# A change to a kernel

A Trainium2 kernel in raw Bass. Each change is traced through the code before it is run; then its result is given, and at the end why.

## The inputs

From the reference program:

~~~python
D_MODEL = 1024
BATCH = 1
SEQ = 1024
DEPTH = 1
CHUNK = 64
Q_BLOCK = 2 * CHUNK
D_MIX = D_MODEL
ATTN_HEADS = 8
HEAD_DIM = 64
D_ATTN = ATTN_HEADS * HEAD_DIM
D_CONV = D_MIX - D_ATTN
CONV_WIDTH = 3
N_EXPERTS = 32
TOP_K = 4
D_EXPERT = D_MODEL
SWIGLU_LIMIT = 7.0
SWIGLU_ALPHA = 1.702
MOE_BLOCK = 128
N_MOD = 6
EPS = 1e-6
SPLITS = (D_ATTN, 2 * D_ATTN, 3 * D_ATTN, 3 * D_ATTN + ATTN_HEADS,
          3 * D_ATTN + ATTN_HEADS + D_CONV, 3 * D_ATTN + ATTN_HEADS + 2 * D_CONV)
D_IN_PROJ = 3 * D_ATTN + ATTN_HEADS + 3 * D_CONV
kernel_name = "hybrid_fox_shortconv_moe_adaln"
_drawn_inputs = setup_inputs
def setup_inputs(seed: int = 0) -> dict:
    key = jax.random.key(seed)
    ks = jax.random.split(key, 20)
    L, D = DEPTH, D_MODEL
    nrm = jax.random.normal
    return {
        "x": nrm(ks[0], (BATCH, SEQ, D), jnp.float32),
        "c": nrm(ks[1], (BATCH, D), jnp.float32),
        "w_ada": nrm(ks[2], (L, D, N_MOD * D), jnp.float32) * (0.5 * D ** -0.5),
        "b_ada": nrm(ks[3], (L, N_MOD * D), jnp.float32) * 0.01,
        "norm1_w": 1.0 + 0.1 * nrm(ks[4], (L, D), jnp.float32),
        "w_in": nrm(ks[5], (L, D, D_IN_PROJ), jnp.float32) * D ** -0.5,
        "b_forget": 3.0 + 0.5 * nrm(ks[6], (L, ATTN_HEADS), jnp.float32),
        "q_norm_w": 1.0 + 0.1 * nrm(ks[7], (L, HEAD_DIM), jnp.float32),
        "k_norm_w": 1.0 + 0.1 * nrm(ks[8], (L, HEAD_DIM), jnp.float32),
        "conv_w": nrm(ks[9], (L, CONV_WIDTH, D_CONV), jnp.float32) * CONV_WIDTH ** -0.5,
        "attn_out_norm_w": 1.0 + 0.1 * nrm(ks[10], (L, D_ATTN), jnp.float32),
        "conv_out_norm_w": 1.0 + 0.1 * nrm(ks[11], (L, D_CONV), jnp.float32),
        "w_out": nrm(ks[12], (L, D_MIX, D), jnp.float32) * D_MIX ** -0.5,
        "norm2_w": 1.0 + 0.1 * nrm(ks[13], (L, D), jnp.float32),
        "w_router": nrm(ks[14], (L, D, N_EXPERTS), jnp.float32) * D ** -0.5,
        "b_router": nrm(ks[15], (L, N_EXPERTS), jnp.float32) * 0.01,
        "w_gate_up": nrm(ks[16], (L, N_EXPERTS, D, 2 * D_EXPERT), jnp.float32) * D ** -0.5,
        "b_gate_up": nrm(ks[17], (L, N_EXPERTS, 2 * D_EXPERT), jnp.float32) * 0.01,
        "w_down": nrm(ks[18], (L, N_EXPERTS, D_EXPERT, D), jnp.float32) * D_EXPERT ** -0.5,
        "b_down": nrm(ks[19], (L, N_EXPERTS, D), jnp.float32) * 0.01,
    }
def setup_inputs(seed=0):
    import zlib
    import numpy as np
    out = dict(_drawn_inputs(seed))
    spreads = {}
    factors = {'b_ada': 3.027,
     'q_norm_w': 3.563,
     'k_norm_w': 3.945,
     'b_router': 6.101,
     'b_gate_up': 29.273,
     'b_down': 35.677}
    for name, (base, spread) in spreads.items():
        noise = np.random.default_rng([zlib.crc32(name.encode()), seed]).standard_normal(out[name].shape)
        drawn = base * np.exp(spread * noise) if base else spread * noise
        out[name] = __import__('jax').numpy.asarray(drawn.astype(out[name].dtype))
    for name, factor in factors.items():
        out[name] = (out[name] * factor).astype(out[name].dtype)
    return out
~~~

## The kernel

This version passes the check below. Parts that the changes do not touch are left out, as marked.

~~~python
import math
from contextlib import ExitStack
import concourse.bass as bass
from concourse import mybir
ALU = mybir.AluOpType
ACT = mybir.ActivationFunctionType
AX_X = mybir.AxisListType.X
F32 = mybir.dt.float32
F32R = mybir.dt.float32r
BF16 = mybir.dt.bfloat16
I32 = mybir.dt.int32
U32 = mybir.dt.uint32
P = 128
EPS = 1e-6
NEG = -(2.0 ** 100)
class Chain:
    def __init__(self, eng, sem, start=0):
        self.eng, self.sem, self.start, self.n = eng, sem, start, 0
    def link(self, ins):
        ins.then_inc(self.sem, 1)
        self.n += 1
        self.eng.wait_ge(self.sem, self.start + self.n)
class Shared:
# ... lines 24 to 30 left out
    def settle(self, eng):
        eng.sem_inc(self.idle, 1)
# ... lines 33 to 35 left out
def shared(nc, ctx, a):
    s = Shared()
    s.T, s.D = a["x"].shape[1], a["x"].shape[2]
    s.NT, s.KT = s.T // P, s.D // P
    s.H, s.HD = a["b_forget"].shape[1], a["q_norm_w"].shape[1]
    s.DA, s.DC = s.H * s.HD, a["conv_w"].shape[2]
    s.CT = s.DC // P
    s.E, s.TOPK = a["w_gate_up"].shape[1], 4
# ... lines 44 to 46 left out
    def sb(name, shape, dt, stack=ctx):
        return stack.enter_context(nc.sbuf_tensor(name, shape, dt))
    s.sb = sb
# ... lines 50 to 58 left out
    s.list_d = dram("list_d", [s.E * s.T, 3], I32)
# ... lines 60 to 69 left out
    s.psum = ctx.enter_context(nc.psum_tensor("psum", [P, 8, 512], F32))
    return s
def project_block(nc, s, a):
    T, D, NT, KT, CT, H, HD, HALF = s.T, s.D, s.NT, s.KT, s.CT, s.H, s.HD, s.HALF
    SW = 256
    PIECE = 2
    NP = KT // PIECE
    psum = s.psum
# ... lines 78 to 82 left out
    for base, kind in ((0, "q"), (DA, "k")):
# ... lines 84 to 90 left out
    for j, (kind, col, w, t0) in enumerate(slabs):
# ... lines 92 to 103 left out
    with ExitStack() as ctx:
        def sb(name, shape, dt, stack=ctx):
            return stack.enter_context(nc.sbuf_tensor(name, shape, dt))
# ... lines 107 to 163 left out
        def store_q(eng, k):
            j, kind, _, h, tile = units[qk_units[k]]
# ... lines 166 to 175 left out
        def conv_square(eng, y):
            eng.wait_ge(csq_ok, y + 1)
            nc.tensor.matmul(psum[:, 6 + y % 2, :], chanmean[:, :], sq[y % 2][:, :], start=(y < 2),
                             stop=(y >= 2 * CT - 2), skip_group_check=True).then_inc(cms_mm, 1)
        def mod_columns(eng, r):
            eng.wait_ge(modrow_ok, r + 1)
            for q in range(SW // P):
                mm = nc.tensor.matmul(psum[:, 4, r * (SW // P) + q:r * (SW // P) + q + 1],
                                      mod_row[r % 2][:, q * P:(q + 1) * P], s.ones_row[:, 0:1],
                                      start=True, stop=True)
            mm.then_inc(cols_mm, 1)
        with nc.Block() as block:
            @block.sync
            def _(sp):
# ... lines 190 to 205 left out
            def _(pool):
# ... lines 207 to 215 left out
                for c, base in ((1, T), (2, s.TOPK * T)):
                    own.link(nc.gpsimd.iota(nolist[:, :, c:c + 1].rearrange("p (a n) c -> p a (n c)", n=P),
                                            pattern=[[0, s.E * T // P // P], [1, P]], base=base,
                                            channel_multiplier=0))
# ... lines 220 to 223 left out
                col = lambda v, n: v.rearrange("a (k p) -> p (a k)", p=n)
# ... lines 225 to 232 left out
                pool.dma_start(s.list_d.rearrange("(p n) a -> p n a", p=P), nolist[:, :, :]).then_inc(nolist_st, 16)
                for k, n in enumerate(qk_units):
# ... lines 235 to 237 left out
                    nc.gpsimd.tensor_tensor(sq[k % 2][:, :], qraw[k % 2][:, :], qraw[k % 2][:, :],
                                            ALU.mult).then_inc(sq_ok, 1)
# ... lines 240 to 243 left out
                for m, n in enumerate(v_units):
                    j, _, _, i, t0 = units[n]
# ... lines 246 to 260 left out
                for k in range(2 * CT):
# ... lines 262 to 265 left out
                    nc.gpsimd.tensor_tensor(sq[k % 2][:, :], s.convn[:, ct, h * HALF:(h + 1) * HALF],
                                            s.convn[:, ct, h * HALF:(h + 1) * HALF], ALU.mult).then_inc(csq_ok, 1)
# ... lines 268 to 273 left out
            def _(act):
# ... lines 275 to 349 left out
                for h in range(2):
                    act.wait_ge(cms_mm, 2 * CT - 1 + h)
                    root(NQK + h, 6)
            @block.vector
            def _(dve):
# ... lines 355 to 358 left out
                nc.vector.tensor_tensor(s.csilu[:, :], cT[:, :], ce[:, 0:KT], ALU.mult).then_inc(csilu_ok, 1)
                def xn(i):
# ... lines 361 to 363 left out
                    nc.vector.tensor_scalar(xin[:, i, :], xin[:, i, :], rs[:, NT + i:NT + i + 1], None,
                                            ALU.mult).then_inc(xnorm, 1)
# ... lines 366 to 368 left out
                for r in range(NADA):
# ... lines 370 to 372 left out
                    nc.vector.tensor_tensor(mod_row[r % 2][:, :], psum[0:1, r % 4, 0:SW],
                                            brow[:, r * SW:(r + 1) * SW], ALU.add).then_inc(modrow_ok, 1)
# ... lines 375 to 378 left out
                nc.vector.scalar_tensor_tensor(gain1[:, :], psum[:, 4, KT:2 * KT], 1.0, n1w[:, :],
                                               ALU.add, ALU.mult).then_inc(mod_ok, 1)
# ... lines 381 to 388 left out
                def h_lo(n):
                    u, kt = n // KT, n % KT
# ... lines 391 to 394 left out
                for u in range(2):
                    for kt in range(KT):
# ... lines 397 to 400 left out
                        nc.vector.tensor_scalar(h32[n % 2][:, :], psum[:, 5 + n % 3, :], gain1[:, kt:kt + 1],
                                                shift1[:, kt:kt + 1], ALU.mult, ALU.add).then_inc(h32_ok, 1)
# ... lines 403 to 406 left out
                def norm_qk(k):
# ... lines 408 to 413 left out
                    nc.vector.scalar_tensor_tensor(stage[k % 2][:, :], qraw[k % 2][:, :], qkw[:, w:w + 1],
                                                   rstd[k % 2][:, :], ALU.mult, ALU.mult).then_inc(qn_ok, 1)
                k = m = 0
                for n, (j, kind, ct, h, tile) in enumerate(units):
# ... lines 418 to 430 left out
                    elif kind == "f":
# ... lines 432 to 434 left out
                        nc.vector.tensor_scalar(fz[:, :], src[0:H, :], bf[:, 0:1], None, ALU.add).then_inc(fz_ok, 1)
# ... lines 436 to 470 left out
                dve.wait_ge(csq_ok, 2 * CT)
# ... lines 472 to 479 left out
            def _(pe):
                pe.wait_ge(csilu_ok, 1)
                pe.wait_ge(consts, 1)
                for r in range(NADA):
# ... lines 484 to 486 left out
                    for k in range(KT):
                        mm = nc.tensor.matmul(psum[0:1, r % 4, 0:SW], s.csilu[:, k:k + 1], raw[r % 2][:, k, :],
                                              start=(k == 0), stop=(k == KT - 1))
                    mm.then_inc(ada_mm, 1)
# ... lines 491 to 493 left out
                def turn_x(n):
                    u, kt = n // KT, n % KT
                    if n >= 3:
                        pe.wait_ge(h32_ok, n - 2)
                    for t in range(4):
                        mm = nc.tensor.transpose(psum[:, 5 + n % 3, t * P:(t + 1) * P],
                                                 xin[:, 4 * u + t, kt * P:(kt + 1) * P], s.ident[:, :])
                    mm.then_inc(hT_mm, 1)
# ... lines 502 to 507 left out
                for n, (j, kind, ct, h, tile) in enumerate(units):
# ... lines 509 to 517 left out
                    steps = [(x_, w_, kt) for kt in range(KT) for x_, w_ in ((hhi, whi), (hhi, wlo), (hlo, whi))]
                    for q, (hx, wx, kt) in enumerate(steps):
                        st, sp_ = q == 0, q == len(steps) - 1
                        if kind == "v":
                            mm = nc.tensor.matmul(psum[:, n % 4, 0:SW], hx[:, kt, h * P:(h + 1) * P],
                                                  wx[j % 2][:, kt, :], start=st, stop=sp_)
                        else:
                            mm = nc.tensor.matmul(psum[:, n % 4, :], wx[j % 2][:, kt, ct * P:(ct + 1) * P],
                                                  hx[:, kt, h * HALF:(h + 1) * HALF], start=st, stop=sp_)
                    mm.then_inc(unit_mm, 1)
# ... lines 528 to 538 left out
                conv_square(pe, 2 * CT - 1)
def attention_block(nc, s, a):
    T, D, NT, KT, H, HD = s.T, s.D, s.NT, s.KT, s.H, s.HD
    psum = s.psum
    QB = 4
    NU = H * NT // QB
    chunks = [(u, kt) for u in range(NU) for kt in range(QB * (u % 2 + 1))]
    NCH = len(chunks)
    BLOCKS = H * NT
    R = 4
    PW = 2048
    NPIECE = 4 * D // PW * KT
    TB, OB = 4, 7
    def first(c):
        u, kt = chunks[c]
        return max(0, kt - QB * (u % 2))
# ... lines 555 to 565 left out
    def copied(c):
        u, kt = chunks[c]
        return u - 1 if kt == 1 and u else None
    def finished(c):
        u, kt = chunks[c]
        return u - 1 if kt == 3 and u else None
# ... lines 572 to 578 left out
    with ExitStack() as ctx:
        def sb(name, shape, dt):
            return ctx.enter_context(nc.sbuf_tensor(name, shape, dt))
# ... lines 582 to 609 left out
        with nc.Block() as block:
            @block.sync
            def _(sp):
# ... lines 613 to 635 left out
            def _(pool):
# ... lines 637 to 639 left out
                nc.gpsimd.affine_select(out=mask32[:, :], in_=mask32[:, :], compare_op=ALU.is_ge, fill=-NEG, base=0,
                                        pattern=[[-1, P]], channel_multiplier=1).then_inc(mask_ok, 1)
# ... lines 642 to 649 left out
                for r in range(NPIECE):
# ... lines 651 to 653 left out
                    own.link(nc.gpsimd.tensor_tensor(wp[r % 2][:, :], wp[r % 2][:, :],
                                                     s.csilu[:, k:k + 1].broadcast_to([P, PW]), ALU.mult))
                    own.link(nc.gpsimd.tensor_tensor(s.modacc[:, cols], s.modacc[:, cols], wp[r % 2][:, :], ALU.add))
# ... lines 657 to 659 left out
            def _(act):
# ... lines 661 to 691 left out
            def _(dve):
# ... lines 693 to 703 left out
                def finish(u):
# ... lines 705 to 710 left out
                    nc.vector.tensor_tensor(s.attn[:, i0:i0 + QB, h * HD:(h + 1) * HD],
                                            psum[:, bank, 0:QB * HD].rearrange("p (a n) -> p a n", n=HD),
                                            rl[:, n0:n0 + QB].rearrange("p (a n) -> p a n", n=1)
                                            .broadcast_to([P, QB, HD]), ALU.mult).then_inc(o_ok, 1)
# ... lines 715 to 727 left out
            def _(pe):
# ... lines 729 to 733 left out
                def scores(n):
# ... lines 735 to 742 left out
                    for c0 in range(0, L, 512):
# ... lines 744 to 748 left out
                        mm = nc.tensor.matmul(to, q2[g][:, rows], k2[g][:, c0:c0 + w], start=False, stop=not diag)
                        if diag:
                            mm = nc.tensor.matmul(to[:, w - P:w], s.ident_r[:, :], s.mask[:, :],
                                                  start=False, stop=True)
                    mm.then_inc(s_mm, 1)
                def turn(c):
                    u, kt = chunks[c]
# ... lines 756 to 759 left out
                    for j in range(j0, QB):
                        mm = nc.tensor.transpose(psum[:, TB + r % 3, (j - j0) * P:(j - j0 + 1) * P],
                                                 probs(NT * h + QB * (u % 2) + j)[:, kt * P:(kt + 1) * P], s.ident[:, :])
                    mm.then_inc(pt_mm, 1)
                def values(c):
                    u, kt = chunks[c]
                    h, at = u // 2, first(c) * P
                    g = h % 2
                    if kt == 0:
# ... lines 769 to 772 left out
                    last = kt == QB * (u % 2 + 1) - 1
                    pe.wait_ge(ptlo_ok, c + 1)
                    for part in (pthi, ptlo):
                        mm = nc.tensor.matmul(psum[:, OB, at:QB * P], vhl[g][:, kt, :], part[c % R][:, 0:QB * P - at],
                                              start=(kt == 0 and part is pthi), stop=(last and part is ptlo),
                                              skip_group_check=True)
                    mm.then_inc(pv_mm, 1)
                def fold_out(u):
# ... lines 781 to 783 left out
                    for j in range(QB):
                        mm = nc.tensor.matmul(psum[:, TB + r % 3, j * HD:(j + 1) * HD], outT[u % 2][:, j * P:(j + 1) * P],
                                              fold[:, :], start=True, stop=True)
                    mm.then_inc(fold_mm, 1)
# ... lines 788 to 801 left out
def mixer_block(nc, s, a):
    T, D, NT, KT, CT, E, K4 = s.T, s.D, s.NT, s.KT, s.CT, s.E, s.TOPK
    psum = s.psum
    SL = 512
    NS = D // SL
    PIECE = 2
    NP = KT // PIECE
    with ExitStack() as ctx:
        def sb(name, shape, dt):
            return ctx.enter_context(nc.sbuf_tensor(name, shape, dt))
        sem = s.semaphores(nc)
        wraw = s.slab
        whi = [sb(f"c_whi{i}", [P, KT, SL], F32R) for i in range(NS)]
        wlo = [sb(f"c_wlo{i}", [P, KT, SL], F32R) for i in range(NS)]
# ... lines 816 to 825 left out
        cthi = [sb(f"c_cthi{i}", [P, CT, P], F32R) for i in range(2)]
        ctlo = [sb(f"c_ctlo{i}", [P, CT, P], F32R) for i in range(2)]
# ... lines 828 to 830 left out
        st = [sb(f"c_st{i}", [P, 8], F32) for i in range(2)]
        lg = sb("c_lg", [P, E], F32)
        top, topi = sb("c_top", [P, 8], F32), sb("c_topi", [P, 8], U32)
        topf, topsum = sb("c_topf", [P, K4], F32), sb("c_topsum", [P, 2 * NT], F32)
        hot, hotpos = sb("c_hot", [P, K4, E], F32), sb("c_hotpos", [P, K4, E], F32)
        pos, slotf = sb("c_pos", [P, E], F32), sb("c_slotf", [P, 2 * K4], F32)
        sel = [sb(f"c_sel{i}", [P, E], BF16) for i in range(2)]
# ... lines 838 to 846 stand in the diff
        whi_ok, wlo_ok = sem("c_whi_ok"), sem("c_wlo_ok")
        consts, pool_own = sem("c_consts"), sem("c_pool_own")
        bc_mm, bc_ok, gain_ok = sem("c_bc_mm"), sem("c_bc_ok"), sem("c_gain_ok")
        assq, an_ok, at_mm, athi_ok, at_ok = sem("c_assq"), sem("c_an_ok"), sem("c_at_mm"), sem("c_athi_ok"), sem("c_at_ok")
        y_mm, x1_ok, ssq2, xn2_ok = sem("c_y_mm"), sem("c_x1_ok"), sem("c_ssq2"), sem("c_xn2_ok")
        x1_st, xn_st = [sem(f"c_x1_st{i}") for i in range(2)], [sem(f"c_xn_st{i}") for i in range(2)]
        h2_mm, h2_ok, lg_mm, sel_ok, pos_mm, slot_ok = (sem("c_" + n) for n in (
            "h2_mm", "h2_ok", "lg_mm", "sel_ok", "pos_mm", "slot_ok"))
        list_st = [sem(f"c_list_st{i}") for i in range(2)]
        cnt_mm, dve_own = sem("c_cnt_mm"), sem("c_dve_own")
# ... lines 857 to 870 stand in the diff
        def past(t, n):
            return not isinstance(t, int) or t >= n
        with nc.Block() as block:
            @block.sync
            def _(sp):
                for dst, src in ((n2bc[:, :], a["norm2_w"].broadcast_to([P, D])),
                                 (awbc[:, :], a["attn_out_norm_w"].broadcast_to([P, s.DA])),
# ... lines 878 to 880 left out
                for j in range(1, NS):
# ... lines 882 to 884 left out
                def step(t, b):
                    i, b = t + 1, 1 - b
                    if not there(i):
                        return
                    if past(i, 2):
                        sp.wait_ge(xn2_ok, i - 1)
                        s.settle(sp)
                        sp.wait_ge(x1_st[b], 8 * (i - b))
                    sp.dma_start(xt[b][:, :], a["x"][0, bass.ds(i * P, P), :]).then_inc(x_in[b], 16)
                steps(sp, step)
                sp.wait_ge(wlo_ok, NP * NS)
# ... lines 896 to 900 left out
                sp.dma_start(s.topw_d[0:T * K4, :].rearrange("(t p r) a -> p t (r a)", p=P, r=K4),
# ... lines 902 to 905 left out
            def _(pool):
                own = Chain(pool, pool_own)
                ones32, tri32 = dump[:, 0:P], dump[:, P:2 * P]
                own.link(nc.gpsimd.memset(dump[:, 0:2 * P], 1.0))
                own.link(nc.gpsimd.affine_select(out=tri32, in_=tri32, compare_op=ALU.is_gt, fill=0.0, base=0,
                                                 pattern=[[1, P]], channel_multiplier=-1))
                own.link(nc.gpsimd.tensor_copy(tri[:, :], tri32))
                own.link(nc.gpsimd.tensor_copy(ones_bf[:, :], ones32))
# ... lines 914 to 933 stand in the diff
            def _(act):
                def split(j):
                    if j:
                        act.wait_ge(w_in, 16 * j)
                    for q in range(NP):
                        part = slice(PIECE * q, PIECE * (q + 1))
                        nc.scalar.activation(whi[j][:, part, :], wraw[:, part, :], ACT.Copy).then_inc(whi_ok, 1)
# ... lines 941 to 946 left out
                def mean_square(i, b):
                    if past(i, 1):
                        act.wait_ge(assq, i)
                    nc.scalar.activation(adump[:, :], s.attn[:, bass.ds(i, 1), :].rearrange("p a n -> p (a n)"),
# ... lines 951 to 954 left out
                    nc.scalar.activation(cthi[b][:, :, :], s.convn[:, :, bass.ds(i * P, P)], ACT.Copy).then_inc(athi_ok, 1)
                def attention_hi(i, b):
                    act.wait_ge(at_mm, i + 1)
                    nc.scalar.activation(athi[b][:, :], psum[:, 4, :], ACT.Copy).then_inc(athi_ok, 1)
                def h2(i, b):
                    act.wait_ge(xn2_ok, i + 1)
                    act.dma_start(s.xn_d[bass.ds(i * P, P), :], xn2[b][:, :]).then_inc(xn_st[b], 16)
# ... lines 962 to 964 left out
                def x1_square(i, b):
                    act.wait_ge(x1_ok, i + 1)
                    act.dma_start(s.acc_d[bass.ds(i * P, P), :], xt[b][:, :]).then_inc(x1_st[b], 16)
                    if past(i, 1):
                        act.wait_ge(ssq2, i)
                    nc.scalar.activation(dump[:, :], xt[b][:, :], ACT.Square, accum_out=st[b][:, 3:4]).then_inc(ssq2, 1)
                    act.wait_ge(ssq2, i + 1)
                    nc.scalar.activation(st[b][:, 4:5], st[b][:, 3:4], ACT.Sqrt, bias=s.eps[:, :],
                                         scale=1.0 / D).then_inc(xrs_ok, 1)
# ... lines 974 to 988 stand in the diff
                    act.wait_ge(xn_st[b], 16 * NT // 2)
            @block.vector
            def _(dve):
                for j in range(NS):
                    for q in range(NP):
                        part = slice(PIECE * q, PIECE * (q + 1))
                        dve.wait_ge(whi_ok, NP * j + q + 1)
                        nc.vector.tensor_tensor(wlo[j][:, part, :], wraw[:, part, :],
                                                whi[j][:, part, :].bitcast(F32), ALU.subtract).then_inc(wlo_ok, 1)
                    if j == 0:
# ... lines 999 to 1001 left out
                        nc.vector.scalar_tensor_tensor(gain2[:, :], psum[:, 6:8, :].rearrange("p b n -> p (b n)"), 1.0,
                                                       n2bc[:, :], ALU.add, ALU.mult).then_inc(gain_ok, 1)
                dve.wait_ge(bc_ok, 3)
                dve.wait_ge(gain_ok, 1)
                def attention_norm(i, b):
# ... lines 1007 to 1010 left out
                    nc.vector.scalar_tensor_tensor(an[b][:, :], s.attn[:, bass.ds(i, 1), :].rearrange("p a n -> p (a n)"),
                                                   row[:, 2:3], awbc[:, :], ALU.mult, ALU.mult).then_inc(an_ok, 1)
                    dve.wait_ge(athi_ok, 2 * i + 1)
                    nc.vector.tensor_tensor(ctlo[b][:, :, :], s.convn[:, :, bass.ds(i * P, P)],
                                            cthi[b][:, :, :].bitcast(F32), ALU.subtract).then_inc(at_ok, 1)
                def attention_lo(i, b):
                    dve.wait_ge(athi_ok, 2 * i + 2)
                    nc.vector.tensor_tensor(atlo[b][:, :], psum[:, 4, :], athi[b][:, :].bitcast(F32),
                                            ALU.subtract).then_inc(at_ok, 1)
                def residual(i, b):
                    dve.wait_ge(y_mm, i + 1)
                    if past(i, 2):
                        dve.wait_ge(xn_st[b], 8 * (i - b))
                    y = psum[:, 2 * b:2 * b + 2, :].rearrange("p b n -> p (b n)")
                    nc.vector.tensor_tensor(xn2[b][:, :], y, gate1[:, :], ALU.mult).then_inc(gated, 1)
                    dve.wait_ge(gated, i + 1)
                    dve.wait_ge(x_in[b], 8 * (i - b) + 16)
                    nc.vector.tensor_tensor(xt[b][:, :], xn2[b][:, :], xt[b][:, :], ALU.add).then_inc(x1_ok, 1)
                def norm2(i, b):
# ... lines 1030 to 1033 left out
                    own.link(nc.vector.scalar_tensor_tensor(xn2[b][:, :], xt[b][:, :], row[:, 5:6], gain2[:, :],
                                                            ALU.mult, ALU.mult))
                    nc.vector.tensor_tensor(xn2[b][:, :], xn2[b][:, :], shift2[:, :], ALU.add).then_inc(xn2_ok, 1)
                def choose(i, b):
                    own = Chain(dve, choose_own, CHOOSE * i)
                    dve.wait_ge(lg_mm, i + 1)
                    own.link(nc.vector.tensor_tensor(lg[:, :], psum[:, 7, 0:E], brbc[:, :], ALU.add))
                    s.settle(dve)
                    own.link(nc.vector.max(top[:, :], lg[:, :]))
                    s.settle(dve)
                    own.link(nc.vector.max_index(topi[:, :], top[:, :], lg[:, :]))
                    own.link(nc.vector.tensor_copy(topf[:, :], topi[:, 0:K4]))
                    nc.vector.tensor_scalar(s.topw_all[:, bass.ds(i, 1), :].rearrange("p a r -> p (a r)"),
                                            top[:, 0:K4], top[:, 0:1], None, ALU.subtract)
                    for r in range(K4):
                        ins = nc.vector.tensor_scalar(hot[:, r, :], iota_e[:, :], topf[:, r:r + 1], None, ALU.is_equal)
                    own.link(ins)
                    nc.vector.tensor_tensor(hotpos[:, 0, :], hot[:, 0, :], hot[:, 1, :], ALU.add)
                    own.link(nc.vector.tensor_tensor(hotpos[:, 1, :], hot[:, 2, :], hot[:, 3, :], ALU.add))
                    nc.vector.tensor_tensor(sel[b][:, :], hotpos[:, 0, :], hotpos[:, 1, :], ALU.add).then_inc(sel_ok, 1)
                    assert own.n == CHOOSE
                def place(i, b):
# ... lines 1056 to 1068 stand in the diff
                            dve.wait_ge(list_st[b], 8 * K4 * (i - b))
                            s.settle(dve)
# ... lines 1071 to 1083 stand in the diff
                    if there(t + 1):
                        attention_norm(t + 1, 1 - b)
# ... lines 1086 to 1097 stand in the diff
                own.link(nc.vector.tensor_reduce(topsum[:, 0:NT], s.topw_all[:, :, :], AX_X, ALU.add))
                own.link(nc.vector.reciprocal(topsum[:, NT:2 * NT], topsum[:, 0:NT]))
                own.link(nc.vector.tensor_tensor(s.topw_all[:, :, :], s.topw_all[:, :, :],
                                                 topsum[:, NT:2 * NT].rearrange("p (t a) -> p t a", a=1)
                                                 .broadcast_to([P, NT, K4]), ALU.mult))
                dve.sem_inc(topw_ok, 1)
                dve.wait_ge(cnt_mm, 1)
                n, more, groups, ends, ones_e = (cnt[:, k * E:(k + 1) * E] for k in range(5))
                own.link(nc.vector.tensor_copy(n, psum[0:1, 7, 0:E]))
                own.link(nc.vector.memset(groups, 1.0))
                own.link(nc.vector.memset(ones_e, 1.0))
                for g in range(1, T // s.GB):
                    own.link(nc.vector.tensor_scalar(more, n, float(g * s.GB), None, ALU.is_gt))
                    own.link(nc.vector.tensor_tensor(groups, groups, more, ALU.add))
                own.link(nc.vector.tensor_tensor_scan(ends, ones_e, groups, 0.0, ALU.mult, ALU.add))
                own.link(nc.vector.memset(s.table[:, :, :], 0))
                own.link(nc.vector.tensor_copy(s.table[:, 0, 1:E + 1], ends))
                own.link(nc.vector.tensor_copy(s.table[:, 1, 0:E], n))
            @block.tensor
            def _(pe):
                for g, at in enumerate((0, 3 * D, D, 2 * D)):
                    for h in range(2):
                        mm = nc.tensor.matmul(psum[:, 2 * g + h, :], s.ones_all[:, :],
                                              s.modacc[:, at + h * 512:at + (h + 1) * 512], start=True, stop=True)
                    mm.then_inc(bc_mm, 1)
                pe.wait_ge(wlo_ok, NS * NP)
                pe.wait_ge(bc_ok, 3)
                pe.wait_ge(gain_ok, 1)
                def turn_attention(i, b):
                    pe.wait_ge(an_ok, i + 1)
                    if past(i, 1):
                        pe.wait_ge(at_ok, 2 * i)
# ... lines 1130 to 1148 stand in the diff
                        pe.wait_ge(h2_ok, i)
                    for k in range(KT):
                        mm = nc.tensor.transpose(psum[:, 5 + k // 4, (k % 4) * P:(k % 4 + 1) * P],
                                                 xn2[b][:, k * P:(k + 1) * P], s.ident[:, :])
                    mm.then_inc(h2_mm, 1)
                def logits(i, b):
                    pe.wait_ge(h2_ok, i + 1)
                    if past(i, 1):
                        pe.wait_ge(sel_ok, i)
                    for k in range(KT):
                        mm = nc.tensor.matmul(psum[:, 7, 0:E], h2T[b][:, k, :], wr[:, k, :],
                                              start=(k == 0), stop=(k == KT - 1))
                    mm.then_inc(lg_mm, 1)
                def positions(i, b):
                    pe.wait_ge(sel_ok, i + 1)
                    nc.tensor.matmul(psum[:, 7, 64:64 + E], tri[:, :], sel[b][:, :], start=True, stop=False)
                    nc.tensor.matmul(psum[:, 7, 64:64 + E], ones_bf[:, :], sel_before[:, :],
# ... lines 1166 to 1185 stand in the diff
    psum = s.psum
    F = a["w_down"].shape[2]
    SL, GB = 512, s.GB
    GU, DN = 2 * F // SL, D // SL
    NRAW, NW = 6, 4
    KH = KT // 2
    LIMIT, ALPHA = 7.0, 1.702
    CAP = LIMIT / (1.0 + math.exp(-ALPHA * LIMIT))
# ... lines 1194 to 1197 left out
    with ExitStack() as ctx:
        def sb(name, shape, dt):
            return ctx.enter_context(nc.sbuf_tensor(name, shape, dt))
# ... lines 1201 to 1207 left out
        entry = [sb(f"d_entry{b}", [P, 3], I32) for b in range(2)]
        roww = [sb(f"d_roww{b}", [P, 1], F32) for b in range(2)]
        rowt = [sb(f"d_rowt{b}", [P, 1], F32) for b in range(2)]
        dest = [sb(f"d_dest{b}", [P, 1], I32) for b in range(2)]
        dest_next = [sb(f"d_dest_next{b}", [P, 1], I32) for b in range(2)]
        two = sb("d_two", [1, 1], I32)
# ... lines 1214 to 1225 left out
        rowi = sb("d_rowi", [P, P], I32)
        colf, coli = sb("d_colf", [P, E], F32), sb("d_coli", [P, E], I32)
# ... lines 1228 to 1239 left out
        at_mm, athi_ok, at_ok, dn_mm, y_ok = (sem("d_" + n) for n in ("at_mm", "athi_ok", "at_ok", "dn_mm", "y_ok"))
# ... lines 1241 to 1257 left out
        def groups(eng, body, wants_two=True):
            with eng.Fori(0, E) as e:
                gs = eng.value_load(s.table[0:1, 0, bass.ds(e, 1)], min_val=0, max_val=2 * E)
                ge = eng.value_load(s.table[0:1, 0, bass.ds(e + 1, 1)], min_val=1, max_val=2 * E)
                n = eng.value_load(s.table[0:1, 1, bass.ds(e, 1)], min_val=0, max_val=T)
# ... lines 1263 to 1279 left out
        with nc.Block() as block:
            @block.sync
            def _(sp):
# ... lines 1283 to 1286 left out
                def load(e, g, n):
                    j, h = HALVES[n]
                    vacated(g, n)
                    if j < GU:
                        at = (j % 2) * F + (j // 2) * SL
                        src = gu[bass.ds(e, 1), h, :, :, at:at + SL]
                    else:
                        at = (j - GU) * SL
                        src = dn[bass.ds(e, 1), h, :, :, at:at + SL]
# ... lines 1296 to 1321 left out
            def _(pool):
                own = Chain(pool, pool_own)
                for b in range(2):
                    own.link(nc.gpsimd.iota(dest_next[b][:, :], pattern=[[0, 1]], base=T, channel_multiplier=1))
# ... lines 1326 to 1329 left out
                def fetch(b, e, gs, g):
                    at = slot_row(pool, e, gs, g, b)
                    pool.dma_start(entry[b][:, :], s.list_d[bass.ds(at, P), :]).then_inc(entry_in[b], 16)
                def gather(b, g, real):
                    pool.wait_ge(entry_in[b], 16 * (g + 1))
                    s.settle(pool)
                    if real:
                        pool.indirect_dma_start(out=xg[b][:, :], out_offset=None, in_=s.xn_d[:, :],
                                                in_offset=bass.IndirectOffsetOnAxis(ap=entry[b][:, 0:1], axis=0)
# ... lines 1339 to 1341 left out
                def weigh(b):
                    pool.indirect_dma_start(out=rowt[b][:, :], out_offset=None, in_=s.topw_d[:, :],
                                            in_offset=bass.IndirectOffsetOnAxis(ap=entry[b][:, 2:3], axis=0)
                                            ).then_inc(roww_in[b], 16)
                def store(g):
                    pool.wait_ge(y_ok, Y_CRED + 2 * DN * g)
                    def scatter(b):
                        pool.indirect_dma_start(out=s.acc_d[:, :],
                                                out_offset=bass.IndirectOffsetOnAxis(ap=dest[b][:, :], axis=0),
                                                in_=yst[b][:, :], in_offset=None, compute_op=ALU.add
                                                ).then_inc(y_st[b], 16)
                    s.settle(pool)
# ... lines 1354 to 1359 left out
                def stored(g):
                    for b in range(2):
                        pool.wait_ge(y_st[b], ST_CRED + 16 * g)
                    s.settle(pool)
                def aim(own):
                    for b in range(2):
                        own.link(nc.gpsimd.tensor_copy(dest[b][:, :], dest_next[b][:, :]))
                        s.settle(pool)
                def setup():
                    own.link(nc.gpsimd.memset(rowi[:, :], -1))
                    own.link(nc.gpsimd.iota(rowi[0:E, :], pattern=[[0, P]], base=0, channel_multiplier=1))
                    own.link(nc.gpsimd.iota(rowi[E:2 * E, :], pattern=[[0, P]], base=0, channel_multiplier=1))
                    own.link(nc.gpsimd.tensor_copy(rowe[:, :], rowi[:, :]))
                    own.link(nc.gpsimd.iota(coli[:, :], pattern=[[1, E]], base=0, channel_multiplier=0))
# ... lines 1374 to 1381 left out
                def body(e, gs, g, blocks):
# ... lines 1383 to 1391 left out
                    for b in range(2):
                        own.link(nc.gpsimd.tensor_copy(dest_next[b][:, :], entry[b][:, 1:2]))
                        s.settle(pool)
                    store(g)
                    own.link(nc.gpsimd.memset(two[:, :], blocks - 1))
                    for b in range(2):
                        pool.wait_ge(roww_in[b], 16 * (g + 1))
                        s.settle(pool)
                        own.link(nc.gpsimd.tensor_copy(roww[b][:, :], rowt[b][:, :]))
                        s.settle(pool)
                    pool.sem_inc(roww_ok, 1)
                    for b in range(2):
                        pool.wait_ge(xg_in[b], 16 * (g + 1))
                        pool.wait_ge(xt_mm[b], 2 * (g + 1))
                        s.settle(pool)
# ... lines 1407 to 1415 left out
                s.settle(pool)
                pool.sem_inc(added, 1)
            @block.scalar
            def _(act):
# ... lines 1420 to 1472 left out
            def _(dve):
# ... lines 1474 to 1487 left out
                def times_sigmoid(g, i, b, sh):
                    dve.wait_ge(sg_ok, pair_count(g, i, b, sh))
                    nc.vector.scalar_tensor_tensor(glu[b][:, :], psum[:, 2 * ((2 * i) % 3) + b, :], LIMIT, sg[b][:, :],
                                                   ALU.min, ALU.mult).then_inc(glu_ok, sh)
# ... lines 1492 to 1495 left out
                def activated(g, i, b, sh):
                    dve.wait_ge(glu_ok, pair_count(g, i, b, sh))
                    dve.wait_ge(up_ok, UP_CRED + pair_count(g, i, b, sh))
                    nc.vector.scalar_tensor_tensor(act_t[b][:, :], glu[b][:, :], CAP, up[b][:, :],
                                                   ALU.min, ALU.mult).then_inc(act_ok, sh)
                def turned(g, i, b, sh):
                    dve.wait_ge(athi_ok, pair_count(g, i, b, sh))
                    nc.vector.tensor_tensor(atlo[b][:, 4 * i:4 * i + 4, :].rearrange("p k n -> p (k n)"),
                                            psum[:, 6 + b, :],
                                            athi[b][:, 4 * i:4 * i + 4, :].rearrange("p k n -> p (k n)").bitcast(F32),
                                            ALU.subtract).then_inc(at_ok, sh)
                def output(g, jd, b, sh):
# ... lines 1508 to 1511 left out
                    nc.vector.scalar_tensor_tensor(yst[b][:, cols], psum[:, 2 * ((GU + jd) % 3) + b, :],
                                                   roww[b][:, 0:1], s.gate2[:, cols], ALU.mult,
                                                   ALU.mult).then_inc(y_ok, sh)
                def body(e, gs, g, blocks):
                    sh = 2 // blocks
                    dve.wait_ge(pick_free, g + 1)
                    nc.vector.tensor_scalar(pick[:, :], rowe[:, :], colf[:, bass.ds(e, 1)], None,
# ... lines 1519 to 1551 left out
                nc.vector.tensor_scalar(braw[0:2 * E, F:2 * F], braw[0:2 * E, F:2 * F], 1.0, None,
                                        ALU.add).then_inc(bup_ok, 1)
# ... lines 1554 to 1563 left out
            def _(pe):
# ... lines 1565 to 1567 left out
                def xt(b, count):
                    pe.wait_ge(xg_in[b], 16 * count)
                    for k in range(KT):
                        mm = nc.tensor.transpose(psum[:, 6 + k // KH, (k % KH) * P:(k % KH + 1) * P],
                                                 xg[b][:, k * P:(k + 1) * P], s.ident[:, :])
                        if k % KH == KH - 1:
                            mm.then_inc(xt_mm[b], 1)
                def turn(g, i, b, sh):
                    pe.wait_ge(act_ok, pair_count(g, i, b, sh))
                    for t in range(4):
                        mm = nc.tensor.transpose(psum[:, 6 + b, t * P:(t + 1) * P], act_t[b][:, t * P:(t + 1) * P],
                                                 s.ident[:, :])
                    mm.then_inc(at_mm, sh)
# ... lines 1581 to 1591 left out
                def half(g, n, b, sh, blocks):
# ... lines 1593 to 1598 left out
                    if j >= GU:
                        pe.wait_ge(at_ok, pair_count(g, h, b, sh))
                    def bias(last):
                        at = (j % 2) * F + (j // 2) * SL if j < GU else 2 * F + (j - GU) * SL
                        mm = nc.tensor.matmul(to, pick[:, :], bhl[:, at:at + SL], start=False, stop=last)
                        if j == GU + DN - 1 and b == blocks - 1:
                            mm.then_inc(pick_free, 1)
# ... lines 1606 to 1609 left out
                    for k in range(KH):
                        if b == 0 and k % 2 == 0:
                            pe.wait_ge(wlo_ok, RAW_CRED + 2 * NH * g + 2 * n + k // 2 + 1)
                        for q, (m_, w_) in enumerate(((hi, whi), (hi, wlo), (lo, whi))):
                            mm = nc.tensor.matmul(to, m_[b][:, KH * h + k, :], w_[n % NW][:, k, :],
                                                  start=(h == 0 and k == 0 and q == 0),
                                                  stop=(h == 1 and k == KH - 1 and q == 2 and j > 0))
                        if b == blocks - 1 and k % 2 == 1 and counted(n, k // 2):
                            mm.then_inc(w_free, 1)
                    if h == 1 and j == 0:
                        if b == 0:
                            pe.wait_ge(pick_ok, g + 1)
                        mm = bias(True)
                    if h == 1:
                        mm.then_inc(gu_mm if j < GU else dn_mm, sh)
                def body(e, gs, g, blocks):
# ... lines 1626 to 1634 left out
                    for n in range(2, NH):
# ... lines 1636 to 1641 left out
                        if n == 10:
                            pe.wait_ge(at_ok, 4 * g + 4)
# ... lines 1644 to 1685 left out
~~~

## The check

Each version is built for the chip and then run in the instruction-level simulator with its race detector on. The run must end, and the outputs must be finite and agree with the reference within bounds. A version can fail by a data race, a semaphore race, a deadlock, NaN or inf, wrong values, a read of memory that it has not written, or a refusal by the build. The simulator fills memory that was never written with NaN and refuses most reads of bytes that still belong to an earlier tile.

## Change 1, to the kernel above

~~~diff
--- before.py
+++ after.py
@@ -838,9 +838,8 @@
         sel_before = sb("c_sel_before", [P, E], BF16)
         tri, ones_bf = sb("c_tri", [P, P], BF16), sb("c_ones_bf", [P, P], BF16)
         iota_e = sb("c_iota_e", [P, E], F32)
-        entry = [[sb(f"c_entry{i}_{r}", [P, 3], I32) for r in range(K4)] for i in range(2)]
-        tokf = sb("c_tokf", [P, NT], F32)
-        slot = [[sb(f"c_slot{i}_{r}", [P, 1], I32) for r in range(K4)] for i in range(2)]
+        entry = sb("c_entry", [P, NT, K4, 3], I32)
+        slot = [sb(f"c_slot{i}", [P, K4], I32) for i in range(2)]
         cnt = sb("c_cnt", [1, 6 * E], F32)
         w_in, small_in, slab_in = sem("c_w_in"), sem("c_small_in"), sem("c_slab_in")
         x_in = [sem(f"c_x_in{i}") for i in range(2)]
@@ -857,14 +856,14 @@
         topw_ok, topw_st = sem("c_topw_ok"), sem("c_topw_st")
         tope_ok, ars_ok, xrs_ok, gated = sem("c_tope_ok"), sem("c_ars_ok"), sem("c_xrs_ok"), sem("c_gated")
         an_own, xn_own, choose_own, place_own = sem("c_an_own"), sem("c_xn_own"), sem("c_choose_own"), sem("c_place_own")
-        CHOOSE, PLACE = 6, 5
+        CHOOSE, PLACE = 6, 4
         def steps(eng, step):
             for t in range(-1, 3):
                 step(t, t % 2)
             with eng.Fori(0, (NT - 4) // 2) as q:
                 step(2 * q + 3, 1)
                 step(2 * q + 4, 0)
-            for t in range(NT - 1, NT + 3):
+            for t in range(NT - 1, NT + 2):
                 step(t, t % 2)
         def there(t):
             return not isinstance(t, int) or 0 <= t < NT
@@ -914,20 +913,18 @@
                 own.link(nc.gpsimd.memset(sel_before[:, :], 0.0))
                 own.link(nc.gpsimd.iota(hotpos[:, 0, :].bitcast(I32), pattern=[[1, E]], base=0, channel_multiplier=0))
                 own.link(nc.gpsimd.tensor_copy(iota_e[:, :], hotpos[:, 0, :].bitcast(I32)))
-                own.link(nc.gpsimd.iota(hotpos[:, 1, 0:NT].bitcast(I32), pattern=[[P, NT]], base=0, channel_multiplier=1))
-                own.link(nc.gpsimd.tensor_copy(tokf[:, :], hotpos[:, 1, 0:NT].bitcast(I32)))
+                for col in range(2):
+                    own.link(nc.gpsimd.iota(entry[:, :, :, col], pattern=[[P, NT], [0, K4]], base=0,
+                                            channel_multiplier=1))
+                own.link(nc.gpsimd.iota(entry[:, :, :, 2], pattern=[[K4 * P, NT], [1, K4]], base=0,
+                                        channel_multiplier=K4))
                 pool.sem_inc(consts, 1)
-                def step(t, b):
-                    i, b = t - 3, 1 - b
-                    if not there(i):
-                        return
+                for i in range(NT):
                     pool.wait_ge(slot_ok, i + 1)
-                    s.settle(pool)
                     for r in range(K4):
                         pool.indirect_dma_start(
-                            out=s.list_d[:, :], out_offset=bass.IndirectOffsetOnAxis(ap=slot[b][r][:, :], axis=0),
-                            in_=entry[b][r][:, :], in_offset=None).then_inc(list_st[b], 16)
-                steps(pool, step)
+                            out=s.list_d[:, :], out_offset=bass.IndirectOffsetOnAxis(ap=slot[i % 2][:, r:r + 1], axis=0),
+                            in_=entry[:, i, r, :], in_offset=None).then_inc(list_st[i % 2], 16)
                 for b in range(2):
                     pool.wait_ge(list_st[b], 16 * K4 * NT // 2)
             @block.scalar
@@ -974,15 +971,16 @@
                 def step(t, b):
                     if there(t + 1):
                         mean_square(t + 1, 1 - b)
-                        attention_hi(t + 1, 1 - b)
                     if there(t - 1):
                         h2(t - 1, 1 - b)
+                    if there(t + 1):
+                        attention_hi(t + 1, 1 - b)
                     if there(t):
                         x1_square(t, b)
                 act.wait_ge(gain_ok, 1)
                 act.wait_ge(consts, 1)
                 steps(act, step)
-                act.wait_ge(slot_ok, NT)
+                act.wait_ge(sel_ok, NT)
                 nc.scalar.activation(s.topw_all[:, :, :], s.topw_all[:, :, :], ACT.Exp).then_inc(tope_ok, 1)
                 for b in range(2):
                     act.wait_ge(x1_st[b], 16 * NT // 2)
@@ -1056,13 +1054,12 @@
                     own = Chain(dve, place_own, PLACE * i)
                     dve.wait_ge(pos_mm, i + 1)
                     own.link(nc.vector.tensor_copy(pos[:, :], psum[:, 7, 64:64 + E]))
-                    nc.vector.tensor_tensor(sel_before[:, :], sel_before[:, :], sel[b][:, :], ALU.add)
+                    if not (isinstance(i, int) and i == NT - 1):
+                        nc.vector.tensor_tensor(sel_before[:, :], sel_before[:, :], sel[b][:, :], ALU.add)
                     own.link(nc.vector.tensor_tensor(hotpos[:, :, :], hot[:, :, :],
                                                      pos[:, :].rearrange("p (a e) -> p a e", a=1).broadcast_to([P, K4, E]),
                                                      ALU.mult))
                     own.link(nc.vector.tensor_reduce(slotf[:, 0:K4], hotpos[:, :, :], AX_X, ALU.add))
-                    own.link(nc.vector.scalar_tensor_tensor(slotf[:, K4:2 * K4], topf[:, :], float(T), slotf[:, 0:K4],
-                                                            ALU.mult, ALU.add))
                     if not isinstance(i, int):
                         s.settle(dve)
                         with dve.If(i > 1):
@@ -1071,13 +1068,8 @@
                     elif i > 1:
                         dve.wait_ge(list_st[b], 8 * K4 * (i - b))
                         s.settle(dve)
-                    for r in range(K4):
-                        nc.vector.tensor_copy(slot[b][r][:, :], slotf[:, K4 + r:K4 + r + 1])
-                        nc.vector.tensor_copy(entry[b][r][:, 0:1], tokf[:, bass.ds(i, 1)])
-                        nc.vector.tensor_copy(entry[b][r][:, 1:2], tokf[:, bass.ds(i, 1)])
-                        ins = nc.vector.tensor_scalar(entry[b][r][:, 2:3], tokf[:, bass.ds(i, 1)], float(K4), float(r),
-                                                      ALU.mult, ALU.add)
-                    own.link(ins)
+                    own.link(nc.vector.scalar_tensor_tensor(slot[b][:, :], topf[:, :], float(T), slotf[:, 0:K4],
+                                                            ALU.mult, ALU.add))
                     dve.sem_inc(slot_ok, 1)
                     assert own.n == PLACE
                 def step(t, b):
@@ -1086,12 +1078,12 @@
                         attention_lo(t + 1, 1 - b)
                     if there(t):
                         residual(t, b)
-                    if there(t - 3):
-                        place(t - 3, 1 - b)
                     if there(t - 2):
-                        choose(t - 2, b)
+                        place(t - 2, b)
                     if there(t):
                         norm2(t, b)
+                    if there(t - 1):
+                        choose(t - 1, 1 - b)
                 steps(dve, step)
                 own = Chain(dve, dve_own)
                 dve.wait_ge(tope_ok, 1)
@@ -1130,19 +1122,21 @@
                     for t in range(CT):
                         mm = nc.tensor.transpose(psum[:, 4, t * P:(t + 1) * P], an[b][:, t * P:(t + 1) * P], s.ident[:, :])
                     mm.then_inc(at_mm, 1)
-                def project(i, b):
-                    pe.wait_ge(at_ok, 2 * i + 2)
-                    if past(i, 2):
-                        pe.wait_ge(x1_ok, i - 1)
-                    for j in range(NS):
-                        for kt in range(KT):
+                def project(i, b, piece):
+                    if piece == 0:
+                        pe.wait_ge(at_ok, 2 * i + 2)
+                        if past(i, 2):
+                            pe.wait_ge(x1_ok, i - 1)
+                    for j, kts in (((0, range(KT)), (1, range(CT))), ((1, range(CT, KT)),))[piece]:
+                        for kt in kts:
                             k = kt % CT
                             hi = athi[b][:, k * P:(k + 1) * P] if kt < CT else cthi[b][:, k, :]
                             lo = atlo[b][:, k * P:(k + 1) * P] if kt < CT else ctlo[b][:, k, :]
                             for q, (m_, w_) in enumerate(((hi, whi), (hi, wlo), (lo, whi))):
                                 mm = nc.tensor.matmul(psum[:, 2 * b + j, :], m_, w_[j][:, kt, :],
                                                       start=(kt == 0 and q == 0), stop=(kt == KT - 1 and q == 2))
-                    mm.then_inc(y_mm, 1)
+                    if piece:
+                        mm.then_inc(y_mm, 1)
                 def turn_norm(i, b):
                     pe.wait_ge(xn2_ok, i + 1)
                     if past(i, 1):
@@ -1166,20 +1160,22 @@
                                      start=False, stop=True).then_inc(pos_mm, 1)
                 def step(t, b):
                     if there(t):
-                        project(t, b)
+                        project(t, b, 0)
+                    if there(t - 1):
+                        turn_norm(t - 1, 1 - b)
                     if there(t + 1):
                         turn_attention(t + 1, 1 - b)
+                    if there(t):
+                        project(t, b, 1)
                     if there(t - 1):
-                        turn_norm(t - 1, 1 - b)
+                        logits(t - 1, 1 - b)
                     if there(t - 2):
-                        logits(t - 2, b)
-                    if there(t - 3):
-                        positions(t - 3, 1 - b)
+                        positions(t - 2, b)
                 pe.wait_ge(consts, 1)
                 pe.wait_ge(small_in, 16 * 4)
                 steps(pe, step)
-                pe.wait_ge(slot_ok, NT)
-                nc.tensor.matmul(psum[:, 7, 0:E], ones_bf[:, :], sel_before[:, :], start=True,
+                nc.tensor.matmul(psum[:, 7, 0:E], ones_bf[:, :], sel_before[:, :], start=True, stop=False)
+                nc.tensor.matmul(psum[:, 7, 0:E], ones_bf[:, :], sel[(NT - 1) % 2][:, :], start=False,
                                  stop=True).then_inc(cnt_mm, 1)
 def expert_block(nc, s, a, out):
     T, D, KT, E = s.T, s.D, s.KT, s.E
~~~

### Trace

1. Hunks in order, with NT=8, K4=4, E=32, T=1024.
 - Buffers: `entry` becomes one [P,8,4,3] int32 tensor, `slot` becomes two [P,4] tensors, and `tokf` goes.
 - `PLACE` goes from 5 to 4, and `steps` ends at t=9 instead of t=10.
 - Pool: three iotas fill `entry`; the scatter loop is unrolled over i; its `s.settle(pool)` goes.
 - Act: `h2(t-1)` moves ahead of `attention_hi(t+1)`; the Exp waits on `sel_ok` instead of `slot_ok`.
 - Vector: `place` skips the last `sel_before` add and writes `slot[b]` in one instruction; `place` now takes t-2 and `choose` t-1.
 - PE: `project` is split into two pieces; `turn_norm`, `logits` and `positions` move; the wait `pe.wait_ge(slot_ok, NT)` goes; the count becomes two matmuls into bank 7, columns 0:32.

2. Entry values. Columns 0 and 1 use `pattern=[[P, NT], [0, K4]]` with multiplier 1, giving 128*i+p, the token. Column 2 gives 512*i+r+4*p = 4*token+r, the former `K4*tok + r`. The view is [P,8,4], which matches the pattern. Each iota is linked on Pool before the scatters issue there. All written columns are the three read by `entry[:, i, r, :]`. Nothing rewrites them, so the DMAs meet no later writer.

3. Slots. `slot[b]` = topf*1024 + slotf, at most 32767, exact in fp32, converted on write to int32. Links in `place` are copy, multiply, reduce and slot: four, equal to `PLACE`. Reuse for static i=7, b=1 waits `list_st[1]` ≥ 8*4*6 = 192, the full total of tiles 1, 3 and 5 (64 each). The operand `slot[i % 2][:, r:r+1]` is a strided [P,1], like `entry[b][:, 0:1]` in the expert block. The purpose of the removed settle stands partly in lines left out; the new Pool wait has a constant value.

4. Step range and parity. The static steps are -1..2, the loop gives 3..6, then 7, 8, 9. `place(t-2, b)` at t=9 is tile 7 with b=1. `choose(t-1, 1-b)` at t=8 is tile 7 with buffer 1. In the loop, t-2 runs 1..4 and t+1 runs 4..7. No tile is missed.

5. Could the new order deadlock? Middle trip t=4.
 - PE: `project(4,·,0)` needs `at_ok` 10, from Vector step 3. `turn_norm(3)` needs `xn2_ok` 4, from `norm2(3)` in Vector step 3. `turn_attention(5)` needs `an_ok` 6, from the start of Vector step 4. `project` piece 1 needs nothing more.
 - Act: `h2(3)` comes after PE `turn_norm(3)`, and `attention_hi(5)` after `turn_attention(5)`, the same order as PE.
 - Vector: `attention_lo(5)` follows Act; `residual(4)` follows `y_mm` 5; `place(2)` needs `pos_mm` 3. PE issues that after `logits(3)`, which needs `h2_ok` 4 and `sel_ok` 3. `sel_ok` 3 is `choose(2)` in Vector step 3. Then `norm2(4)` and `choose(3)` follow.
 No cycle. The first trips (t=-1: attention only; t=1: `logits(0)` and `choose(0)`) and t=8, 9 have fewer waits.

6. Split projection. Piece 0 runs bank 2b fully and bank 2b+1 for kt 0..3; piece 1 runs kt 4..7 of bank 2b+1. In between, PE writes banks 5, 6 and 4. Does a `start` there disturb the open group? The Trainium skill's PSUM page confines the clearing to the bank written, so no. `y_mm` fires only in piece 1, after the last `cthi`/`ctlo` read; `athi`/`atlo` are used only in piece 0. Their rewrite for tile t+1 follows `at_mm` t+2, which PE issues after `project(t-1)`.

7. Running count. `positions(t-1)` waits `sel_ok` t, set by `choose(t-1)`, which Vector issues after `place(t-2)` added tile t-2. So `sel_before` holds tiles 0..t-2, as needed. `place(t-2)` overwrites it only after `pos_mm` t-1. At the end `positions(7)` waited `sel_ok` 8, so `sel_before` holds tiles 0..6 and `sel[1]` holds tile 7; their sum gives the right counts. `place(7)` skips its add, so no write races the final matmul on `sel_before`.

8. Exp now waits `sel_ok` 8. `topw_all` for tile 7 is written in `choose(7)` ahead of linked Vector instructions and of the `sel_ok` increment, and `place` does not touch it. This closes.

9. Bank 7 inside the loop. Does a Vector read of bank 7 ever meet a PE write? `place(2)` copies columns 64:96 after `pos_mm` 3. The next PE write, `logits(4)`, waits `sel_ok` 4, from `choose(3)`, which follows `place(2)`. `choose(3)` reads 0:32 after `place(2)` has already waited for `positions(2)`. The bank is therefore handed over in turn.

10. Bank 7 at the end. PE at t=9 issues `positions(7)` with `.then_inc(pos_mm, 1)`, then leaves `steps` and issues `nc.tensor.matmul(psum[:, 7, 0:E], ones_bf[:, :], sel_before[:, :], start=True, stop=False)` with no wait. Vector at t=9 runs `dve.wait_ge(pos_mm, i + 1)` with value 8, then `tensor_copy(pos[:, :], psum[:, 7, 64:64 + E])`. Is there an edge from that copy to the count matmuls? PE's last wait was `sel_ok` 8, raised in `choose(7)` at t=8, before `place(7)`. The removed `slot_ok` wait at 8, raised at the end of `place(7)`, was the ordering edge. None remains.

11. Do disjoint columns excuse it? The bytes differ: 0:32 against 64:96 of the bank, all four quadrants in both. The Trainium skill's PSUM page states that a TensorE write and a VectorE read of one bank and quadrant collide even at disjoint columns, and asks for a semaphore guard by bank. Two N=32 matmuls can finish before the copy begins, so a real overlap is possible rather than certain; the absence of an ordering edge is certain on every schedule.

12. Weighing. Deadlock, values, indices and the count come out sound. The one fault is the unordered pair on bank 7 at the tail, between the Vector copy of tile 7's positions and the two count matmuls. If the detector judges by bank, it reports this pair; if it judges only by bytes or by real overlap, the version would pass. The forecast is a data race through a PSUM bank conflict.

Verdict before the run: it fails with a data race (chance of passing: 36 in 100).

### Result

The version failed with a data race.

~~~text
PsumBankConflict: PSUM bank conflict (core 0): DVE READ(psum) and the earlier PE WRITE(psum) both use PSUM bank 7, partitions 0-31, and nothing orders them: the earlier instruction is PE instruction #2930 and engine DVE is only synchronized with PE instructions through #2928.
Prior Instruction I-6717 :  PE Matmult out=[dt.float32@psum_set+3584:[[4096, 128], [1, 32]]] in=[dt.bfloat16@c_sel1_set:[[32, 128], [1, 32]], dt.bfloat16@c_ones_bf_set:[[128, 128], [1, 128]]] start_tensor_calc=False stop_tensor_calc=True tile_size=(128, 128) tile_position=(0, 0)  update:S[c_cnt_mm]++1
Current Instruction I-6157 : DVE TensorCopy wait:S[c_pos_mm]>=8 out=[dt.float32@c_pos_set:[[32, 128], [1, 32]]] in=[dt.float32@psum_set+3648:[[4096, 128], [1, 32]]]  update:S[c_place_own]++1
~~~

## Trying a fix

Step 10 found this pair and step 11 the rule. I-6157 is tile 7's `pos` copy, at psum 3648 behind `c_pos_mm` 8; I-6717, PE #2930, is the second count matmul, at 3584, beyond the synchronized #2928. The count needs a wait for that copy: `place_own` reaches 29 there.

~~~diff
--- before.py
+++ after.py
@@ -1175,4 +1175,5 @@
                 pe.wait_ge(small_in, 16 * 4)
                 steps(pe, step)
+                pe.wait_ge(place_own, PLACE * (NT - 1) + 1)
                 nc.tensor.matmul(psum[:, 7, 0:E], ones_bf[:, :], sel_before[:, :], start=True, stop=False)
                 nc.tensor.matmul(psum[:, 7, 0:E], ones_bf[:, :], sel[(NT - 1) % 2][:, :], start=False,
~~~

Tile 7's copy is the first link of its chain, so count 29 means the read is over before either count matmul starts. PE has already issued `positions(7)`, so no cycle arises. The later increments, 30 to 32, follow the counted one through the chain's own waits, so they should be no semaphore race. What remains is a later fault hidden by this stop, perhaps around the removed Pool settle or in left-out lines; both look unlikely. Chance of passing: 88 in 100.

The patched version passed the check.

The run confirms that PE's wait for 29 on `place_own` orders tile 7's copy before both count matmuls, and that no second fault showed; the patched version was not run on a chip. It cures the fault. Only the overlap of the count with that copy is given up; the rest of `place(7)` may still run beside it. Restoring the `slot_ok` wait would also do, with more order.

## Why change 1 failed

The deciding rule, on the Trainium skill's PSUM page, is that two engines sharing a bank and quadrant need ordering even at disjoint columns. Before the change, `pe.wait_ge(slot_ok, NT)` held the count matmul until tile 7's copy was done.

On a chip an overlap raises `PSUM_COLLISION` and can return wrong reads, by that page; whether timing makes them overlap is not run.

The trace in hindsight. Step 10 decided it, and it holds. The result settles the doubt in steps 11 and 12 whether the detector judges by bank or by bytes: disjoint columns did not excuse the pair. Step 12 named no second fault, and the patched version showed none. Step 3's remark on the removed settle rested partly on left-out lines and is not what failed.

To carry over. When a change deletes a wait before a matmul, list every other engine's read or write of that PSUM bank in the quadrants that the matmul writes, at any column, and check that each one is still ordered either before the matmul or after it.
